# A change to a kernel

A Trainium2 kernel in Tile. Each change is traced through the code before it is run; then its result is given, and at the end why.

## The inputs

From the reference program:

~~~python
D_MODEL = 1024
BATCH = 1
SEQ = 1024
DEPTH = 1
HEAD_DIM = 64
MIX_WIDTH = D_MODEL
N_FOX_HEADS = MIX_WIDTH // (2 * HEAD_DIM)
N_SWA_HEADS = MIX_WIDTH // (2 * HEAD_DIM)
N_SWA_KV_HEADS = 2
SWA_GROUP = N_SWA_HEADS // N_SWA_KV_HEADS
WINDOW = 128
Q_BLOCK = 128
ROPE_THETA = 10000.0
N_MEM = 256
N_XATTN_HEADS = 4
XATTN_HEAD_DIM = D_MODEL // N_XATTN_HEADS
N_GROUPS = 4
EXPERTS_PER_GROUP = 8
N_EXPERTS = N_GROUPS * EXPERTS_PER_GROUP
TOP_K_IN_GROUP = 2
D_EXPERT = 512
ROW_BLOCK = 128
LN_EPS = 1e-5
FOX_W = N_FOX_HEADS * HEAD_DIM
SWA_Q_W = N_SWA_HEADS * HEAD_DIM
SWA_KV_W = N_SWA_KV_HEADS * HEAD_DIM
IN_SIZES = (FOX_W, FOX_W, FOX_W, N_FOX_HEADS, SWA_Q_W, SWA_KV_W, SWA_KV_W)
IN_PROJ_W = sum(IN_SIZES)
kernel_name = 'hybrid_fox_swa_sink_hmoe_deepnorm'
~~~

The reference program's inputs, by name, type and shape:

~~~text
x: float32 [1, 1024, 1024]
mem: float32 [1, 256, 1024]
positions: int32 [1, 1024]
w_in: float32 [1, 1024, 2312]
b_forget: float32 [1, 8]
sinks: float32 [1, 8]
w_mix_out: float32 [1, 1024, 1024]
ln_mix_g: float32 [1, 1024]
ln_mix_b: float32 [1, 1024]
w_xq: float32 [1, 1024, 1024]
w_xkv: float32 [1, 1024, 2048]
w_xout: float32 [1, 1024, 1024]
ln_x_g: float32 [1, 1024]
ln_x_b: float32 [1, 1024]
w_route_group: float32 [1, 1024, 4]
b_route_group: float32 [1, 4]
w_route_expert: float32 [1, 4, 1024, 8]
b_route_expert: float32 [1, 4, 8]
w_exp_gate: float32 [1, 32, 1024, 512]
w_exp_up: float32 [1, 32, 1024, 512]
w_exp_down: float32 [1, 32, 512, 1024]
ln_ffn_g: float32 [1, 1024]
ln_ffn_b: float32 [1, 1024]
~~~

## The kernel

This version passes the check below. Parts that the changes do not touch are left out, as marked.

~~~python
import math
from contextlib import ExitStack
import numpy as np
import concourse.bass as bass
import concourse.tile as tile
from concourse import mybir
from concourse._compat import with_exitstack
F32 = mybir.dt.float32
F32R = mybir.dt.float32r
BF16 = mybir.dt.bfloat16
I32 = mybir.dt.int32
U32 = mybir.dt.uint32
AF = mybir.ActivationFunctionType
OP = mybir.AluOpType
AX = mybir.AxisListType
P = 128
T = 1024
NT = T // P
D = 1024
ND = D // P
NEXP = 32
DE = 512
NEG = -1.0e30
ALPHA = 2.0 ** 0.25
EPS = 1e-5
GSC = 2.0 / ALPHA
SLOTS_A = 19
SLOTS = 27
CAPE = 1024
PRE = [6, 7, 8, 9, 10, 12, 16, 24]
WX = 32
RX = 17
NR = 7
COMB = [((1, 3), (3, 5), (5, 7), (7, 9)), ((1, 3), (3, 5), (5, 7), (7, 9)), ((1, 2), (2, 3), (3, 4), (4, 5)), ((0, 0), (1, 1))]
FAR = 1 << 20
LOWS = {"xl", "wol", "Al", "B0"}
LONG = {"xh", "xl", "woh", "wol", "Ah", "Al", "B0", "B1", "g2v", "b2v", "g1v", "b1v", "cs_", "cB", "rt", "fs", "zero", "wm"}
def f(ap):
    return ap.bitcast(F32)
def MANUAL(tc):
    return None
@with_exitstack
def layer(ctx, tc, xT, x, memT, pos, wqk, wv, wf, wsq, wskv, b_forget, sinks, w_out, g1, b1,
          wxkv, wxqT, wxo, g2, b2, gb2, wr, br, wgu, wd, g3, b3, invf, out, dbg=None):
    nc = tc.nc
    consts = ctx.enter_context(tc.tile_pool(name="consts", bufs=1))
    sm = ctx.enter_context(tc.tile_pool(name="small", bufs=2))
    dr = ctx.enter_context(tc.tile_pool(name="dr", bufs=1, space=bass.MemoryType.DRAM))
    pools = ExitStack()
    ps = pools.enter_context(tc.tile_pool(name="ps", bufs=1, space=bass.MemoryType.PSUM))
    psS = pools.enter_context(tc.tile_pool(name="psS", bufs=1, space=bass.MemoryType.PSUM))
    blk = ExitStack()
    s4p = ctx.enter_context(tc.tile_pool(name="s4", bufs=SLOTS))
    r0p = ctx.enter_context(tc.tile_pool(name="r0p", bufs=NR))
    s4a = pools.enter_context(tc.tile_pool(name="s4a", bufs=SLOTS_A - NR))
# ... lines 56 to 58 left out
    blk.enter_context(tc.block(schedule_with_timeline_sim=True))
    nlow = {}
    def s4(name, shape=(P, 1024), dt=F32):
        if name in LOWS:
            nlow[name] = nlow.get(name, 0) + 1
            if nlow[name] <= NR:
                return r0p.tile(list(shape), dt, tag="r0", name=name)
        if name in LONG:
            return s4a.tile(list(shape), dt, tag="s4a", name=name)
        return s4p.tile(list(shape), dt, tag="s4", name=name)
    def pw1(name, shape=(P, 512), dt=F32):
        return ps.tile(list(shape), dt, tag="w", name=name, bufs=4)
    def pS(name, shape=(P, 1024)):
        return psS.tile(list(shape), F32, tag="S", name=name, bufs=2)
    pav = pw1
    mm = nc.tensor.matmul
    def split(raw, hi, lo):
        nc.scalar.activation(hi, raw, AF.Copy)
        nc.vector.tensor_sub(lo, raw, f(hi))
    def mm3(o, ah, al, bh, bl, st, sp):
        mm(o, ah, bh, start=st, stop=False, skip_group_check=True)
        mm(o, ah, bl, start=False, stop=False, skip_group_check=True)
        mm(o, al, bh, start=False, stop=sp, skip_group_check=True)
    class Stream:
        def __init__(self, name, srcs, shape, ahead=2):
            self.name, self.srcs, self.shape, self.ahead = name, srcs, list(shape), ahead
            self.raw, self.hl = {}, {}
            self.nl = self.ns = 0
        def load(self, n):
            while self.nl < min(n, len(self.srcs)):
                r = s4(self.name + "r", self.shape)
                nc.sync.dma_start(r, self.srcs[self.nl])
                self.raw[self.nl] = r
                self.nl += 1
        def split(self, n):
            self.load(n)
            while self.ns < min(n, len(self.srcs)):
                hi, lo = s4(self.name + "h", self.shape, F32R), s4(self.name + "l", self.shape, F32R)
                split(self.raw.pop(self.ns), hi, lo)
                self.hl[self.ns] = (hi, lo)
                self.ns += 1
        def get(self, i, pre=1):
            self.split(i + 1)
            self.load(i + 1 + self.ahead)
            self.split(i + 1 + pre)
            return self.hl.pop(i)
    def weave(main, fill):
        for want in main:
            got = 0.0
            while got < want:
                c = next(fill, None)
                if c is None:
                    break
                got += c
    def drain(g):
        for _ in g:
            pass
    def bcast(name, src, pool=None, n=D, q=None):
        v_ = s4(name, (P, n)) if pool is None else pool.tile([P, n], F32, name=name)
        (q or nc.gpsimd).dma_start(v_, bass.AP(tensor=src.tensor, offset=src.offset, ap=[[0, P], [1, n]]))
        return v_
    oT_d = dr.tile([NT, P, ND, P], F32, name="oT_d")
    h1_d = dr.tile([T, D], F32, name="h1_d")
    h2_d = dr.tile([T, D], F32, name="h2_d")
    c_d = dr.tile([8, T], F32, name="c_d")
    y_d = dr.tile([2 * T, D], F32, name="y_d")
    xr, kvr = [], []
    wf_sb = consts.tile([P, ND, 32], F32, name="wf_sb")
    nc.vector.memset(wf_sb, 0.0)
    for k in range(ND):
        r, w = s4("xraw"), None
        xr.append(r)
        if k % 4 == 0:
            w = s4("wskvr", (P, 4, 256))
            kvr.append(w)
        if k == 0:
            for a in range(2):
                nc.sync.dma_start(r[:, 512 * a:512 * a + 512], xT[0][:, 512 * a:512 * a + 512])
                ks = slice(a, 1 + 3 * a)
                nc.sync.dma_start(w[:, ks], wskv[0][:, ks])
            continue
# ... lines 140 to 146 left out
    identF = consts.tile([P, P], F32, name="identF")
    nc.vector.tensor_scalar(identF, jp, 0.0, None, op0=OP.is_equal)
    identR = consts.tile([P, P], F32R, name="identR")
    nc.vector.tensor_copy(identR, identF)
    identB = consts.tile([P, P], BF16, name="identB")
    nc.vector.tensor_copy(identB, identF)
    low = consts.tile([P, P], BF16, name="low")
    nc.vector.tensor_scalar(low, jp, 0.0, None, op0=OP.is_gt)
    onesB = consts.tile([P, P], BF16, name="onesB")
    nc.vector.memset(onesB, 1.0)
    upto = consts.tile([P, P], F32, name="upto")
    nc.vector.tensor_scalar(upto, jp, 0.0, None, op0=OP.is_ge)
    onesF = consts.tile([P, P], F32, name="onesF")
    nc.vector.memset(onesF, 1.0)
    causal = consts.tile([P, P], BF16, name="causal")
    nc.vector.tensor_scalar(causal, jp, 0.0, -NEG, op0=OP.is_gt, op1=OP.mult)
    sel = consts.tile([P, 8], F32, name="sel")
# ... lines 164 to 166 left out
    SQ = Stream("wsq", [wsq[a] for a in range(4)], (P, 2, 512))
    WV = Stream("wv", [wv[h, a] for h in range(2) for a in range(2)],
                (P, 4, 256))
    QK = Stream("wqk", [wqk[i] for i in range(8)], (P, 8, P))
    WK = Stream("wk", [wxkv[c] for c in range(8)], (P, 8, P))
    WO = Stream("wo", [w_out[k] for k in range(ND)], (P, 1024))
    XQ = Stream("wxq", [wxqT[c] for c in range(8)], (P, 1024))
    WVm = Stream("wvm", [wxkv[8 + c] for c in range(8)], (P, 8, P))
    XO = Stream("wxo", [wxo[c] for c in range(8)], (P, 1024))
    ME = [Stream("mem", [memT[a] for a in range(2)], (P, 4, 256))
# ... lines 177 to 180 left out
    pi = consts.tile([P, NT], I32, name="pi")
    nc.gpsimd.dma_start(pi, pos)
    iv = consts.tile([P, 32], F32, name="iv")
    nc.gpsimd.dma_start(iv, bass.AP(tensor=invf.tensor, offset=invf.offset, ap=[[0, P], [1, 32]]))
    sinkB = consts.tile([P, 8], F32, name="sinkB")
    nc.gpsimd.dma_start(sinkB, bass.AP(tensor=sinks.tensor, offset=sinks.offset, ap=[[0, P], [1, 8]]))
    nsink = consts.tile([P, 8], F32, name="nsink")
    pf_ = consts.tile([P, NT], F32, name="pf_")
    def rotary():
# ... lines 190 to 205 left out
        sr = rt[:, 3]
        nc.vector.tensor_scalar(sr, rr, lim, -lim, op0=OP.min, op1=OP.max)
        nc.scalar.activation(sinT, sr, AF.Sin)
        nc.scalar.activation(sr, rr, AF.Sin, scale=0.5)
# ... lines 210 to 212 left out
    def masks():
        wm = s4("wm", (P, 2, 256))
        maskW, mask0 = wm[:, 0], wm[:, 1]
        nc.vector.tensor_scalar(maskW[:, 0:P], jp, 0.0, NEG, op0=OP.is_le, op1=OP.mult)
        nc.vector.tensor_scalar(maskW[:, P:], jp, 0.0, NEG, op0=OP.is_gt, op1=OP.mult)
        nc.vector.tensor_scalar(mask0[:, 0:P], jp, 0.0, NEG, op0=OP.is_gt, op1=OP.mult)
        nc.vector.memset(mask0[:, P:], NEG)
        return maskW, mask0
    KV = [pS("pkv", (P, 4, 256)) for _ in range(2)]
    pf = [pw1("pf") for _ in range(2)]
    xh, xl, wk_h, wk_l = [], [], [], []
    for k in range(ND):
        h_, l_ = s4("xh", dt=F32R), s4("xl", dt=F32R)
        xh.append(h_)
        xl.append(l_)
        if k % 4 == 0:
            w_h, w_l = s4("wskvh", (P, 4, 256), F32R), s4("wskvl", (P, 4, 256), F32R)
            wk_h.append(w_h)
            wk_l.append(w_l)
        if k == 0:
            for a in range(2):
                c, ks = slice(512 * a, 512 * a + 512), slice(a, 1 + 3 * a)
                split(xr[k][:, c], h_[:, c], l_[:, c])
                split(kvr[0][:, ks], w_h[:, ks], w_l[:, ks])
# ... lines 237 to 240 left out
        for t in range(NT):
            ts = slice(t * P, t * P + P)
            mm3(KV[t // 4][:, t % 4], h_[:, ts], l_[:, ts], wk_h[k // 4][:, k % 4], wk_l[k // 4][:, k % 4],
                k == 0 and t % 2 == 0, k == ND - 1)
# ... lines 245 to 258 left out
    KH = [s4("KH", dt=F32R) for _ in range(2)]
    KL = [s4("KL", dt=F32R) for _ in range(2)]
    Vs = s4("Vs", (P, NT, P))
    def rope_(o, z, n, t):
        t2 = s4("t2", (P, n, 2, 32))
        z4 = z.rearrange("p (h a d) -> p h a d", a=2, d=32)
        o4 = o.rearrange("p (h a d) -> p h a d", a=2, d=32)
        cb = cosT[:, t, None, :].to_broadcast([P, 2 * n, 32])
        sb = sinT[:, t, None, :].to_broadcast([P, n, 32])
        nc.vector.tensor_mul(o.rearrange("p (h d) -> p h d", d=32), z.rearrange("p (h d) -> p h d", d=32), cb)
        nc.vector.tensor_mul(t2[:, :, 0], z4[:, :, 1], sb)
        nc.vector.tensor_mul(t2[:, :, 1], z4[:, :, 0], sb)
        nc.gpsimd.tensor_sub(o4[:, :, 0], o4[:, :, 0], t2[:, :, 0])
        nc.gpsimd.tensor_add(o4[:, :, 1], o4[:, :, 1], t2[:, :, 1])
# ... lines 273 to 292 left out
    def k_flip(b, nk):
        ts = slice(4 * b * P, (4 * b + 4) * P)
        for a in range(4):
            pt = pw1("ptk", (P, 4, P), F32R)
            for t in range(4):
                nc.tensor.transpose(pt[:, t], nk[a // 2][:, t, a % 2].rearrange("p a d -> p (a d)"), identR)
            src = f(pt.rearrange("p t c -> p (t c)"))
            if a < 2:
                nc.vector.tensor_copy(KH[a][:, ts], src)
            else:
                nc.scalar.activation(KL[a - 2][:, ts], src, AF.Copy)
            yield
# ... lines 305 to 315 left out
        ns = s4("ns", (P, 8, 2, 64), F32R)
# ... lines 317 to 320 left out
    def q_flip(t):
        n2 = qst[t].rearrange("p h a d -> p h (a d)")
        qs_t = s4("qsw", (P, 8, P), F32R)
        for b in range(2):
            pt = pw1("ptq", (P, 4, P), F32R)
            for a in range(4):
                nc.tensor.transpose(pt[:, a], n2[:, 4 * b + a], identR)
            if b:
                nc.vector.tensor_copy(qs_t[:, 4:8], f(pt))
            else:
                nc.scalar.activation(qs_t[:, 0:4], f(pt), AF.Copy)
        qst[t] = qs_t
    V = {}
    def v_proj(half, t):
        if t % 4 == 0:
            V[half, t // 4] = s4("V", (P, 4, 256))
        pv = pw1("pv", (P, 256))
        ts = slice(t * P, t * P + P)
        for k in range(ND):
            h_, l_ = WV.hl[2 * half + k // 4]
            mm3(pv, xh[k][:, ts], xl[k][:, ts], h_[:, k % 4], l_[:, k % 4], k == 0, k == ND - 1)
            yield 328
        nc.scalar.activation(V[half, t // 4][:, t % 4], pv, AF.Copy)
    def swa_main():
        st = {}
        def score(t, g):
            if g == 0:
                q_flip(t)
            keys = slice(max(t - 1, 0) * P, max(t - 1, 0) * P + 256)
            S = pS("Ss", (P, 4, 256))
            for j in range(4):
                mm(S[:, j], qst[t][:, 4 * g + j], KH[g][:, keys], start=j % 2 == 0, stop=False,
                   skip_group_check=True)
                mm(S[:, j], qst[t][:, 4 * g + j], KL[g][:, keys], start=False, stop=True,
                   skip_group_check=True)
            st[t, g] = S
        def soft1(t, g):
            S = st[t, g]
            m_ = sm.tile([P, 4], F32, name="m_")
# ... lines 360 to 363 left out
            es = sm.tile([P, 4], F32, name="es")
            nc.vector.tensor_sub(es, m_, nsink[:, 4 * g:4 * g + 4])
            nc.scalar.activation(es, es, AF.Exp)
            l_ = sm.tile([P, 4], F32, name="l_")
# ... lines 368 to 372 left out
        def soft2(t, g):
            p_, l_, es = st[t, g]
            nc.vector.tensor_add(l_, l_, es)
            nc.vector.reciprocal(l_, l_)
            for j in range(4):
                nc.vector.tensor_scalar(p_[:, j], p_[:, j], l_[:, j:j + 1], None, op0=OP.mult)
        def flip(t, g):
            p_ = st[t, g][0]
            pw = s4("ptw", (P, 2, 512))
            for kb in range(2 if t else 1):
                pt = pw1("ptp", (P, 4, P))
                for j in range(4):
                    nc.tensor.transpose(pt[:, j], p_[:, j, kb * P:kb * P + P], identF)
                if kb:
                    nc.vector.tensor_copy(pw[:, kb], pt.rearrange("p a b -> p (a b)"))
                else:
                    nc.scalar.activation(pw[:, kb], pt.rearrange("p a b -> p (a b)"), AF.Copy)
            st[t, g] = pw
        def value(t):
            av = pw1("avs")
            nk = 2 if t else 1
            for kb in range(nk):
                for g in range(2):
                    mm(av[64 * g:64 * g + 64, :], Vs[:, max(t - 1, 0) + kb, 64 * g:64 * g + 64],
                       st[t, g][:, kb], start=kb == 0, stop=kb == nk - 1, skip_group_check=True)
            o_ = sm.tile([P, 4, P], F32, name="osw", tag="o2k")
            nc.scalar.activation(o_.rearrange("p a b -> p (a b)"), av, AF.Copy)
            nc.gpsimd.dma_start(oT_d[t][:, 4:8, :], o_)
# ... lines 401 to 416 left out
    def with_flips(g, f_):
        for n, c in enumerate(g):
            yield c
            if n % 2:
                next(f_, None)
# ... lines 422 to 462 left out
    def run_sums():
        lf, pre = fox_c
        pc_ = pw1("pcs", (P, 8 * NT))
        mm(pc_, upto, lf.rearrange("p h t -> p (h t)"), start=True, stop=False)
        mm(pc_, onesF, pre.rearrange("p h t -> p (h t)"), start=False, stop=True)
        cs1 = sm.tile([P, 8 * NT], F32, name="cs1")
        nc.vector.tensor_copy(cs1, pc_)
        pt = pw1("pcT", (8 * NT, P))
        nc.tensor.transpose(pt, cs1, identF)
        cs2 = sm.tile([8 * NT, P], F32, name="cs2")
        nc.vector.tensor_copy(cs2, pt)
        nc.gpsimd.dma_start(c_d.rearrange("h (t p) -> (h t) p", p=P), cs2)
    def fox_proj(p, res):
        QS = []
# ... lines 477 to 490 left out
        KS = [s4("KS", (P, T), F32R) for _ in range(2)]
# ... lines 492 to 504 left out
        CB = [bcast("cB", c_d[2 * p + h, :]) for h in range(2)]
        res.append((QS, KS, K2, CB))
    def fox_main(p, QS, KS, K2, CB, scale):
        st, PT = {}, {}
        def score(i, h):
# ... lines 510 to 512 left out
            S = pS("S")
# ... lines 514 to 523 left out
            m_ = sm.tile([P, 1], F32, name="fm")
# ... lines 525 to 527 left out
            l_ = sm.tile([P, 1], F32, name="fl")
            nc.scalar.activation(p_[:, 0:n], S[:, 0:n], AF.Exp, bias=m_, scale=-1.0, accum_out=l_)
            st[i, h] = (p_, l_)
        def soft2(i, h):
            n = (i + 1) * P
            p_, l_ = st[i, h]
            nc.vector.reciprocal(l_, l_)
            nc.vector.tensor_scalar(p_[:, 0:n], p_[:, 0:n], l_, None, op0=OP.mult)
# ... lines 536 to 551 left out
        def value(i2):
# ... lines 553 to 563 left out
            o_ = sm.tile([P, 2, P], F32, name="ofx", tag="o2k")
# ... lines 565 to 595 left out
    def fill2():
        yield from fill1()
        yield from fox_proj(0, res)
# ... lines 599 to 611 left out
    nhalf = consts.tile([P, 1], F32, name="nhalf")
    nc.vector.memset(nhalf, -0.5)
    def norm1(y, res_, o):
        nc.vector.scalar_tensor_tensor(o, res_, ALPHA, y, op0=OP.mult, op1=OP.add)
        st6 = sm.tile([P, 2, 6], F32, name="st6")
        for a in range(2):
            nc.vector.bn_stats(st6[:, a], o[:, a * 512:a * 512 + 512])
        mv = sm.tile([P, 2], F32, name="mv")
        nc.vector.bn_aggr(mv, st6)
        rs = sm.tile([P, 1], F32, name="rs")
        nc.gpsimd.tensor_scalar(rs, mv[:, 1:2], EPS, None, op0=OP.add)
        nc.gpsimd.tensor_tensor(rs, rs, nhalf, op=OP.pow)
        return mv, rs
    def norm2(t_, mv, rs, g, b, o):
        nc.vector.scalar_tensor_tensor(t_, t_, mv[:, 0:1], g, op0=OP.subtract, op1=OP.mult)
        nc.vector.scalar_tensor_tensor(o, t_, rs, b, op0=OP.mult, op1=OP.add)
# ... lines 628 to 630 left out
    def ld_o(t):
        if t < NT:
            raw_o[t] = s4("ot", (P, ND, P))
            nc.sync.dma_start(raw_o[t], oT_d[t])
    def ld_x(t):
        if t < NT:
            raw_x[t] = s4("xt")
            nc.sync.dma_start(raw_x[t], x[t * P:t * P + P, :])
    def sp_o(t):
        if t < NT:
            a, b = s4("oh", (P, ND, P), F32R), s4("ol", (P, ND, P), F32R)
            split(raw_o.pop(t), a, b)
            o_hl[t] = (a, b)
    h1T, h1s = {}, {}
    def h1_flip(t):
        h1 = h1s.pop(t)
        h1T[t] = s4("h1t", (P, ND, P))
        for n in range(2):
            pt = pw1("pth", (P, 4, P))
            for j in range(4):
                nc.tensor.transpose(pt[:, j], h1[:, (4 * n + j) * P:(4 * n + j + 1) * P], identF)
            if n:
                nc.vector.tensor_copy(h1T[t][:, 4:8], pt)
            else:
                nc.scalar.activation(h1T[t][:, 0:4], pt, AF.Copy)
    h1s2 = {}
    def h1_split(t):
        if t < NT:
            h1s2[t] = s4("h1h", (P, ND, P), F32R), s4("h1l", (P, ND, P), F32R)
            split(h1T.pop(t), *h1s2[t])
    XSPLIT = {6: 1, 7: 2}
# ... lines 662 to 710 left out
    for _ in range(7):
# ... lines 712 to 716 left out
    def x_flip(t):
        p8 = pxs.pop(t).rearrange("p a (c b) -> p (a c) b", b=P)
        th, tl = s4("Pxh", (P, 8, P), F32R), s4("Pxl", (P, 8, P), F32R)
        for n in range(2):
            pt = pw1("ptx", (P, 4, P))
            for j in range(4):
                nc.tensor.transpose(pt[:, j], p8[:, 4 * n + j], identF)
            split(pt, th[:, 4 * n:4 * n + 4], tl[:, 4 * n:4 * n + 4])
        pTx[t] = (th, tl)
    zero = s4("zero")
    nc.vector.memset(zero, 0.0)
    for t in range(NT):
# ... lines 729 to 732 left out
        S = pS("Sx", (P, 4, 256))
# ... lines 734 to 738 left out
        m_ = sm.tile([P, 4], F32, name="xm")
# ... lines 740 to 742 left out
        l_ = sm.tile([P, 4], F32, name="xl_")
# ... lines 744 to 750 left out
        if t == NT - 3:
            ME[1].load(2)
        if t == NT - 2:
            WVm.load(2)
            ME[1].split(2)
            WVm.split(1)
    Bh, Bl = {}, {}
    def b_main():
        m_ = [ME[1].get(0), ME[1].get(1)]
        for h in range(4):
            vh, vl = s4("vh", (P, 2, 256), F32R), s4("vl", (P, 2, 256), F32R)
            for c in range(2):
                hi, lo = WVm.get(2 * h + c)
                if c == 0:
                    XO.load(2 * h + 2)
                pk = pw1("pvm", (P, 256))
                for k in range(ND):
# ... lines 768 to 770 left out
                yield 2600
            ws = [XO.get(2 * h, pre=1), XO.get(2 * h + 1, pre=0)]
            for n in range(2):
                Bh[h, n], Bl[h, n] = s4(f"B{n}", (P, 2, 512), F32R), s4(f"B{n}", (P, 2, 512), F32R)
            for mb in range(2):
                ms = slice(mb * P, mb * P + P)
                for n in range(2):
                    cs = slice(n * 512, n * 512 + 512)
                    pb = pw1("pb")
                    for c in range(2):
# ... lines 781 to 792 left out
    gb_sb = consts.tile([P, 2, ND], F32, name="gb_sb")
    nc.gpsimd.dma_start(gb_sb, gb2)
    br40 = consts.tile([P, 40], F32, name="br40")
# ... lines 796 to 798 left out
    wg = consts.tile([P, ND, 80], F32, name="wg")
# ... lines 800 to 807 left out
    csn = consts.tile([P, 40], F32, name="csn")
    nc.vector.tensor_scalar(csn, pgb[:, 0:40], -1.0, None, op0=OP.mult)
    nc.vector.tensor_add(br40, br40, pgb[:, 40:80])
    i36 = consts.tile([P, 36], I32, name="i36")
    nc.gpsimd.iota(i36, pattern=[[1, 36]], base=0, channel_multiplier=0)
    base = consts.tile([P, 36], F32, name="base")
    nc.vector.tensor_scalar(base[:, 0:4], i36[:, 0:4], 1024.0, None, op0=OP.mult)
    nc.vector.tensor_scalar(base[:, 4:36], i36[:, 4:36], -4.0, 1024.0, op0=OP.add, op1=OP.mult)
    tok = consts.tile([P, NT], I32, name="tok")
    nc.gpsimd.iota(tok, pattern=[[P, NT]], base=0, channel_multiplier=1)
    M36 = consts.tile([P, NT, 36], BF16, name="M36")
    Mc = consts.tile([P, NT + 1, 36], BF16, name="Mc")
    nc.vector.memset(Mc[:, 0], 0.0)
    prow = consts.tile([P, NT, 8], I32, name="prow")
# ... lines 822 to 824 left out
    asg = consts.tile([P, NT, 2, 2], I32, name="asg")
# ... lines 826 to 829 left out
    rec_d = dr.tile([NEXP * CAPE, 2], I32, name="rec_d")
    grec_d = dr.tile([32 * T, 8], I32, name="grec_d")
# ... lines 832 to 835 left out
    io_i = consts.tile([P, P], I32, name="io_i")
    nc.gpsimd.iota(io_i, pattern=[[1, P]], base=1, channel_multiplier=0)
    io1 = consts.tile([P, P], BF16, name="io1")
    nc.vector.tensor_copy(io1, io_i)
    tokc = consts.tile([P, NT, 2], BF16, name="tokc")
# ... lines 841 to 844 left out
    acc2 = consts.tile([P, 2, 2], F32, name="acc2")
    nc.vector.memset(acc2, 0.0)
    xg2 = []
    def first_rows():
        ig = consts.tile([P, 2], I32, name="ig")
        nc.vector.scalar_tensor_tensor(ig, acc2[:, :, 1], float(P), acc2[:, :, 0], op0=OP.mult, op1=OP.add)
        for c in range(2):
            x_ = s4("xg")
            i_ = nc.gpsimd.indirect_dma_start(
                out=x_, out_offset=None, in_=h2_d,
                in_offset=bass.IndirectOffsetOnAxis(ap=ig[:, c:c + 1], axis=0))
            xg2.append((x_, i_.ins.name))
    lgt = consts.tile([P, 2, 40], F32, name="lgt")
    oh2 = [consts.tile([P, 2, 64], F32, name=f"oh2{a}") for a in "ab"]
    for o_ in oh2:
        nc.vector.memset(o_, 0.0)
    io32 = consts.tile([P, 32], F32, name="io32")
    nc.vector.tensor_copy(io32, i36[:, 0:32])
    rts = {}
    def route_a(t, pl):
# ... lines 865 to 868 left out
        m8 = sm.tile([P, 2, 8], F32, name="m8")
        i8 = sm.tile([P, 2, 8], U32, name="i8")
        q_ = sm.tile([P, 8], F32, name="rq")
        nc.vector.max(m8[:, 0], lg[:, 0:8])
        nc.vector.max_index(i8[:, 0], m8[:, 0], lg[:, 0:8])
        goh = sm.tile([P, 4], F32, name="goh")
        nc.vector.tensor_tensor(goh, io32[:, 0:4], i8[:, 0, 0:1].to_broadcast([P, 4]), op=OP.not_equal)
        el = sm.tile([P, 32], F32, name="el")
        nc.vector.scalar_tensor_tensor(el.rearrange("p (g e) -> p g e", e=8),
                                       goh[:, :, None].to_broadcast([P, 4, 8]), NEG,
                                       lg[:, 8:40].rearrange("p (g e) -> p g e", e=8),
                                       op0=OP.mult, op1=OP.add)
        nc.vector.max(m8[:, 1], el)
        nc.vector.max_index(i8[:, 1], m8[:, 1], el)
        oh12 = oh2[t % 2][:, :, 0:32]
# ... lines 884 to 891 left out
        _, _, m8, q_ = rts[t][:4]
# ... lines 893 to 904 left out
    def route_b(t, first=False):
# ... lines 906 to 908 left out
        vs = sm.tile([P, 2], F32, name="vs")
        nc.vector.scalar_tensor_tensor(vs, pr[:, 4:6], 1.0, M36[:, t, 4:6], op0=OP.add, op1=OP.mult)
        oh = sm.tile([P, 2, P], BF16, name="oh")
        nc.vector.tensor_tensor(oh, io1[:, None, :].to_broadcast([P, 2, P]),
                                vs[:, :, None].to_broadcast([P, 2, P]), op=OP.is_equal)
        rk = sm.tile([P, 36], F32, name="rk")
        rts[t] += (rk, oh)
        if first:
            rows2(t)
            first_rows()
            gates_(t)
        nc.vector.tensor_add(rk, pr, base)
    def rows2(t):
        oh = rts[t][-1]
        po = pav("po", (P, 2, 2))
        for c in range(2):
            mm(po[:, c], oh[:, c], tokc[:, t], start=True, stop=True)
        nc.vector.tensor_add(acc2, acc2, po)
    def route_c(t):
        if t < NT - 1:
            rows2(t)
        goh, oh12, _, _, rk, _ = rts.pop(t)
        nc.vector.tensor_mul(oh12, oh12, rk[:, None, 4:36].to_broadcast([P, 2, 32]))
        with nc.allow_low_precision(reason="a whole number below 2^24 and zeros"):
            nc.vector.tensor_reduce(prow[:, t, 1:3], oh12, axis=AX.X, op=OP.add)
        new = []
        for c in (1, 2):
            new.append(nc.gpsimd.indirect_dma_start(
                out=rec_d, out_offset=bass.IndirectOffsetOnAxis(ap=prow[:, t, c:c + 1], axis=0),
                in_=asg[:, t, c - 1], in_offset=None))
        gp = sm.tile([P, 3], I32, name="gp")
        o_ = oh2[t % 2]
        nc.vector.tensor_mul(o_[:, 0, 39:64:8], goh, rk[:, 0:4])
        with nc.allow_low_precision(reason="a whole number below 2^24 and zeros"):
            nc.vector.tensor_reduce(gp[:, 0:1], o_[:, :, 7:64:8], axis=AX.XY, op=OP.add)
        nc.vector.tensor_scalar(gp[:, 1:2], gp[:, 0:1], P - 1, 3,
                                op0=OP.bitwise_and, op1=OP.logical_shift_left)
        nc.vector.tensor_scalar(gp[:, 2:3], gp[:, 0:1], 7, 7,
                                op0=OP.logical_shift_right, op1=OP.bitwise_and)
        nc.vector.tensor_scalar(gp[:, 0:1], gp[:, 0:1], 31 * T, None, op0=OP.bitwise_and)
        nc.vector.tensor_tensor(gp[:, 0:1], gp[:, 0:1], gp[:, 1:2], op=OP.bitwise_or)
        nc.vector.tensor_tensor(gp[:, 0:1], gp[:, 0:1], gp[:, 2:3], op=OP.bitwise_or)
        new.append(nc.gpsimd.indirect_dma_start(
            out=grec_d, out_offset=bass.IndirectOffsetOnAxis(ap=gp[:, 0:1], axis=0),
            in_=prow[:, t, :], in_offset=None))
        for i_ in new:
            for j_ in scat:
                tc.declare_no_dep(i_.ins, j_.ins, reason="distinct slots")
            scat.append(i_)
    order = list(range(4))
    for g in range(3):
        for k in range(4):
            order += [8 * g + 4 + k, 8 * g + 8 + k]
    order = order[:20] + [20, 21, 24, 22, 23] + list(range(25, 32))
    order = order[:20] + [20, 21, 24, 22, 25, 26, 27, 28, 29, 30, 23, 31]
    assert sorted(order) == list(range(NEXP)) and order[-1] == NEXP - 1
    WG = {}
    def ld_w(e, ks, q=None, alloc=s4):
        if e < NEXP:
            for k in ks:
                w_ = alloc("wgu" if k < ND else "wd")
                i_ = (q or nc.sync).dma_start(w_, wgu[e, k * P:k * P + P].rearrange("p a c -> p (a c)") if k < ND
                                       else wd[e, (k - ND) * P:(k - ND + 1) * P])
                if (e, k) == (order[PRE[-1] // 12], PRE[-1] % 12):
                    tc.add_manual_dep(i_.ins, xg2[1][1], mybir.DependencyInfo(
                        mybir.DependencyClass.Sync, mybir.DependencyReason.DATA), reason="order")
                WG[e, k] = w_
    todo = [(s, k) for s in range(NEXP) for k in range(12)]
    def r0_(name):
        return r0p.tile([P, 1024], F32, tag="r0", name=name)
    def ld_ws(n):
        while NEXP * 12 - len(todo) < n and todo:
            s, k = todo.pop(0)
            i = 12 * s + k - RX
            if 0 <= i < 3 * (NR + SLOTS) and i % (NR + SLOTS) < NR:
                ld_w(order[s], [k], alloc=r0_)
            else:
                ld_w(order[s], [k])
    hrs = {}
    def ld_h1(t):
        if t < NT:
            hrs[t] = s4("hr")
            nc.sync.dma_start(hrs[t], h1_d[t * P:t * P + P, :])
    uT, stats = {}, {}
    def u_flip(t, n):
        u = nst[t][0]
        if n == 0:
            uT[t] = s4("uT", (P, ND, P))
        pt = pw1("pt2", (P, 4, P))
        for j in range(4):
            nc.tensor.transpose(pt[:, j], u[:, (4 * n + j) * P:(4 * n + j + 1) * P], identF)
        nc.scalar.activation(uT[t][:, 4 * n:4 * n + 4], pt, AF.Copy)
    def logits(t):
        pl = pw1("pl", (P, 40))
        u = uT.pop(t)
        for k in range(ND):
            mm(pl, u[:, k], wg[:, k, 0:40], start=k == 0, stop=k == ND - 1)
        return pl
    HALF = [slice(0, 512), slice(512, 1024)]
    nst = {}
    def norm_pre(t, py, a):
        c = HALF[a]
        if a == 0:
            nst[t] = s4("h2"), sm.tile([P, 2, 6], F32, name="st6")
        h2, st6 = nst[t]
        nc.vector.scalar_tensor_tensor(h2[:, c], hrs[t][:, c], ALPHA, py[a], op0=OP.mult, op1=OP.add)
        nc.vector.bn_stats(st6[:, a], h2[:, c])
    def norm_stats(t):
        hrs.pop(t)
        mv = sm.tile([P, 2], F32, name="mv")
        nc.vector.bn_aggr(mv, nst[t][1])
        rs = sm.tile([P, 1], F32, name="rs")
        nc.gpsimd.tensor_scalar(rs, mv[:, 1:2], EPS, None, op0=OP.add)
        nc.gpsimd.tensor_tensor(rs, rs, nhalf, op=OP.pow)
        stats[t] = mv, rs
    def norm_post(t):
        h2 = nst.pop(t)[0]
        mv, rs = stats[t]
        for c in HALF:
            nc.vector.scalar_tensor_tensor(h2[:, c], h2[:, c], mv[:, 0:1], g2v[:, c], op0=OP.subtract, op1=OP.mult)
        for c in HALF:
            nc.vector.scalar_tensor_tensor(h2[:, c], h2[:, c], rs, b2v[:, c], op0=OP.mult, op1=OP.add)
        (nc.gpsimd if t < NT - 1 else nc.scalar).dma_start(h2_d[t * P:t * P + P, :], h2)
# ... lines 1032 to 1034 left out
    for t in range(NT):
        th, tl = pTx.pop(t)
        py = [pS("py2")[:, 0:512] for _ in range(2)]
        ld_h1(t + 1)
        for n in range(2):
            c = HALF[n]
            for k in range(8):
                mm3(py[n], th[:, k], tl[:, k], Bh[k // 2, n][:, k % 2], Bl[k // 2, n][:, k % 2], k == 0, k == 7)
                if (n, k) == (0, 1) and t > 0:
                    u_flip(t - 1, 1)
                    norm_post(t - 1)
                if (n, k) == (0, 3) and t > 0:
                    route_a(t - 1, logits(t - 1))
                    gates_(t - 1)
                if (n, k) == (1, 0):
                    norm_pre(t, py, 0)
                if (n, k) == (1, 2) and t > 0:
                    route_b(t - 1)
                if (n, k) == (1, 3):
                    u_flip(t, 0)
                if (n, k) == (1, 4) and t > 0:
                    route_c(t - 1)
                if (n, k) == (1, 5) and t + 1 < NT:
                    x_flip(t + 1)
        norm_pre(t, py, 1)
# ... lines 1060 to 1071 left out
    route_a(NT - 1, logits(NT - 1))
    route_b(NT - 1, first=True)
    route_c(NT - 1)
    pc = pw1("pc", (P, 36))
    mm(pc, onesB, Mc[:, NT], start=True, stop=True)
    cnt = consts.tile([P, 36], I32, name="cnt")
    nc.vector.tensor_copy(cnt, pc)
    cls = consts.tile([1, NEXP + 1], I32, name="cls")
    nc.vector.tensor_scalar(cls[:, 0:NEXP], cnt[0:1, 4:36], 1, 0, op0=OP.subtract, op1=OP.max)
    nc.vector.tensor_scalar(cls[:, 0:NEXP], cls[:, 0:NEXP], 2 * P - 1, None, op0=OP.min)
    nc.vector.tensor_scalar(cls[:, 0:NEXP], cls[:, 0:NEXP], 5, None, op0=OP.arith_shift_right)
    ov = sm.tile([1, 2], F32, name="ov")
    nc.vector.tensor_reduce(ov[:, 0:1], pc[0:1, 4:36], axis=AX.X, op=OP.max)
    nc.vector.tensor_reduce(ov[:, 1:2], pc[0:1, 0:3], axis=AX.X, op=OP.max)
    nc.vector.scalar_tensor_tensor(cls[:, NEXP:NEXP + 1], ov[:, 0:1], 2.0, ov[:, 1:2], op0=OP.mult, op1=OP.max)
    tail.close()
    blk.close()
    pools.close()
    m4p = ctx.enter_context(tc.tile_pool(name="m4", bufs=1, reuse_waits="tile"))
    psm = ctx.enter_context(tc.tile_pool(name="psm", bufs=1, space=bass.MemoryType.PSUM, reuse_waits="tile"))
    def pm(name, shape, bufs):
        return psm.tile(list(shape), F32, tag=name, name=name, bufs=bufs)
    def m4(name, tag, bufs, shape=(P, 1024), dt=F32):
        return m4p.tile(list(shape), dt, tag=tag, name=name, bufs=bufs)
    kinds = {k_: n for n, k_ in enumerate(
        [("t", r0) for r0 in (0, 64, 96, 128, 160, 192)] + [("y", 0), ("y", P)])}
    gkinds = {k_: n for n, k_ in enumerate((a, r0) for a in "AB" for r0 in (0, 64, P, P + 64))}
    ri = m4("ri", "xo", 1, (NEXP, 2, 2 * P, 2), I32)
    nc.gpsimd.dma_start(ri[:, 0].rearrange("p c o -> p (c o)"),
# ... lines 1101 to 1106 left out
    idx = consts.tile([P, len(kinds), NEXP], I32, name="idx")
    gts = consts.tile([P, 8, NEXP], I32, name="gts")
    ra, rg = rt_[:, 0], rt_[:, 1]
    for q in range(4):
        rows = slice(32 * q, 32 * q + 32)
        for k0, k1, b0 in ((0, 1, 0), (1, 6, 2)) if q == 0 else ((0, 1, 1), (5, 6, 7)) if q == 1 else ():
            nc.vector.tensor_scalar(idx[rows, k0:k1], ra[:, b0:b0 + k1 - k0], 1, None, op0=OP.arith_shift_right)
# ... lines 1114 to 1116 left out
    def ix(key, e):
        return idx[:, kinds[key], e:e + 1]
    def gx(key, e):
        return gts[:, gkinds[key], e:e + 1].bitcast(F32)
    ET = mybir.EngineType
    def free(i_, keys):
        for k_ in keys:
            tc.declare_no_dep(i_.ins, group=k_, reason="distinct rows")
    def gather(dst, src, ix_, lim):
        return nc.gpsimd.indirect_dma_start(
            out=dst, out_offset=None, in_=src, in_offset=bass.IndirectOffsetOnAxis(ap=ix_, axis=0),
            bounds_check=lim, oob_is_err=False)
    def xp(xg, xt_, r0, n, part):
        rows = slice(r0, r0 + n)
        pt = pm("w", (P, 4, n), 4)
        for j in range(4):
            c = 4 * part + j
            nc.tensor.transpose(pt[:, j], xg[rows, c * P:c * P + P], identF[rows, rows])
        dst = xt_[:, 4 * part:4 * part + 4, rows]
        if part:
            nc.vector.tensor_copy(dst, pt)
        else:
            nc.scalar.activation(dst, pt, AF.Copy)
    class Unit:
        def __init__(self, R, e, gate, xrow, r0, y):
            self.R, self.e, self.gate, self.xrow, self.r0, self.y = R, e, gate, xrow, r0, y
        def up(self, xt_, r0, k):
            R, e = self.R, self.e
# ... lines 1145 to 1157 left out
        def flip(self):
            nb = 2 if self.R == 64 else 1
            pt = pm("w", (P, nb, P), 4)
            for c in range(nb):
                nc.tensor.transpose(pt[:, c], self.a[:, c * P:c * P + P], identF)
            self.aT = m4("aT", "aT", 2, (P, nb, P))
            nc.scalar.activation(self.aT, pt, AF.Copy)
        def down(self):
            R, e = self.R, self.e
            n = P // R
            w = D // n
            self.py = py = pm("pyd", (P, w), 2)
            for c in range(4):
                lt = self.aT[:, c % 2, 64 * (c // 2):64 * (c // 2) + 64] if R == 64 else \
                    self.aT[:, 0, 32 * c:32 * c + 32]
                for h in range(n):
                    mm(py[R * h:R * h + R], lt, WG[e, ND + c][:, h * w:h * w + w],
                       start=c == 0, stop=c == 3, skip_group_check=True)
        def store(self):
            R, e = self.R, self.e
            n = P // R
            w = D // n
            to = slice(self.r0, self.r0 + R)
            for h in range(n):
                rows, c = slice(R * h, R * h + R), slice(h * w, h * w + w)
                nc.vector.scalar_tensor_tensor(self.y[to, c], self.py[rows], self.gate[rows], self.xrow[to, c],
                                               op0=OP.mult, op1=OP.add)
    def scatter(e, y, dst):
        i_ = nc.gpsimd.indirect_dma_start(
            out=y_d, out_offset=bass.IndirectOffsetOnAxis(ap=dst, axis=0),
            in_=y, in_offset=None, bounds_check=2 * T - 1, oob_is_err=False)
        free(i_, [f"y{g}" for g in range(4)] + [f"c{g}" for g in range(4) if g != e // 8])
        tc.add_to_no_dep_group(f"y{e // 8}", i_.ins)
    PEN, ACT_, DVE_, POOL = ET.PE, ET.Activation, ET.DVE, ET.Pool
    EW = [PEN, ACT_, DVE_, POOL]
    gra = m4("gra", "gra", 1, (P, 5, 8, 8), I32)
    cb = {}
    def gra_load(a, b, to, q):
        q.dma_start(gra[:, to:to + b - a].rearrange("p g j c -> p g (j c)"),
                    grec_d.rearrange("(g p j) c -> p g (j c)", p=P, j=8)[:, a:b])
    fi = consts.tile([P, 2, 2, 4], I32, name="fi")
    own = idx[:, kinds["y", 0]:kinds["y", 0] + 2, 7:NEXP:8]
    nc.vector.tensor_scalar(fi[:, 0], own, 1, None, op0=OP.arith_shift_right)
    nc.vector.tensor_scalar(fi[:, 1], own, 1, None, op0=OP.bitwise_xor)
    def fx(n, b, e):
        return fi[:, n, b, e // 8:e // 8 + 1]
    def y_gather(r_, ix_, g):
        i_ = gather(r_, y_d, ix_, 2 * T - 1)
        free(i_, [f"y{a}" for a in range(4) if a != g])
        tc.add_to_no_dep_group(f"c{g}", i_.ins)
    def comb_load(g, j, row=None):
        cb[g, j] = r0, r1 = [r0_(n) for n in ("r0", "r1")]
        gr = gra[:, g if row is None else row, j]
        for r_, c in ((r0, 5), (r1, 6)):
            y_gather(r_, gr[:, c:c + 1], g)
    def ln(t_):
        n = t_.shape[0]
        st6 = sm.tile([P, 2, 6], F32, name="st6")
        for a in range(2):
            nc.vector.bn_stats(st6[0:n, a], t_[:, a * 512:a * 512 + 512])
        mv = sm.tile([P, 2], F32, name="mv")
        nc.vector.bn_aggr(mv[0:n], st6[0:n])
        return mv[0:n]
    def ln_out(t_, mv, o_, ix_, again=False):
        n = t_.shape[0]
        rs = sm.tile([P, 1], F32, name="rs")[0:n]
        nc.gpsimd.tensor_scalar(rs, mv[:, 1:2], EPS * GSC * GSC, None, op0=OP.add)
        nc.gpsimd.tensor_tensor(rs, rs, nhalf[0:n], op=OP.pow)
        norm2(t_, mv, rs, g3v[0:n], b3v[0:n], o_)
        i_ = nc.gpsimd.indirect_dma_start(
            out=out, out_offset=bass.IndirectOffsetOnAxis(ap=ix_, axis=0),
            in_=o_, in_offset=None, bounds_check=T - 1, oob_is_err=False)
        if not again:
            free(i_, ["out"])
            tc.add_to_no_dep_group("out", i_.ins)
    def comb_a(g, j):
        r0, r1 = cb[g, j]
        nc.vector.tensor_add(r0, r0, r1)
        cb[g, j] = r0, r1, ln(r0)
    def comb_b(g, j, row=None):
        r0, r1, mv = cb.pop((g, j))
        ln_out(r0, mv, r1, gra[:, g if row is None else row, j, 0:1], row is not None)
    def comb_ab(g, j):
        comb_a(g, j)
        comb_b(g, j)
    CE = [ET.DVE, ET.Pool, ET.Activation]
    def comb_rest(g, j0, n_g):
        for j in range(j0, 9):
            if j < 8:
                when(n_g > j * P if j > j0 else None, comb_load, g, j)
            if j > j0:
                when(n_g > (j - 1) * P if j - 1 > j0 else None, comb_ab, g, j - 1)
    def when(cond, fn, *a):
        if cond is None:
            fn(*a)
        else:
            with tc.If(cond):
                fn(*a)
    def block(e, n_e, j):
        iw = sm.tile([P, 4, 2], I32, name="iw")
        r0 = e * CAPE + j * P
# ... lines 1259 to 1270 left out
        for u in range(2):
            with tc.If(n_e > j * P + 64 * u):
                un = Unit(64, e, iw[:, 2 + u, 1:2].bitcast(F32), xo, 64 * u, y_)
                for k in range(ND):
# ... lines 1275 to 1279 left out
    def overflow():
        for e in range(NEXP):
            n_e = nc.values_load(cnt[0:1, 4 + e:5 + e], engines=EW, min_val=0, max_val=T)
            with tc.If(n_e > 2 * P):
                ld_w(e, range(12), nc.gpsimd)
                for j in range(0 if e % 8 == 7 else 2, T // P):
                    with tc.If(n_e > j * P):
                        block(e, n_e, j)
        for g in range(4):
            for row, c in ((g, g), (4, 4 + 8 * g + 7)):
# ... lines 1290 to 1292 left out
                for j in range(8):
                    with tc.If(n_g > j * P):
                        comb_load(g, j, row)
                        comb_a(g, j)
                        comb_b(g, j, row)
    xgs, xts, ns = {}, {}, {}
    def ld_g(s):
        if s < NEXP:
            e = order[s]
            ns[s] = nc.values_load(cnt[0:1, 4 + e:5 + e], engines=[POOL], min_val=0, max_val=T)
            if s < 2:
                xgs[s] = xg2[s][0]
                return
            xgs[s] = m4("xg", "xg", 3)
            gather(xgs[s][0:64], h2_d, idx[0:64, kinds["t", 0], e:e + 1], T - 1)
            with tc.If(ns[s] > 64):
                gather(xgs[s][64:96], h2_d, ix(("t", 64), e)[0:32], T - 1)
                with tc.If(ns[s] > 96):
                    gather(xgs[s][96:128], h2_d, ix(("t", 96), e)[0:32], T - 1)
    def nxt(s, part):
        if s < NEXP:
            xp(xgs[s], xts[s], 0, 64, part)
    def units(s, c):
        e = order[s]
        n = c // 2 + 1
        Rs = [64] * (n - 1) + [64 if c % 2 else 32]
        ks = [("A" if R == 64 else "B", 64 * i) for i, R in enumerate(Rs)]
        ys = [m4("y_", "y_", 2) for _ in range(0, n, 2)]
        us = [Unit(R, e, gx(k_, e), xgs[s] if i < 2 else xos[s], 64 * (i % 2), ys[i // 2])
              for i, (R, k_) in enumerate(zip(Rs, ks))]
        xo_ = m4("xoT", "xoT", 1, (P, ND, P)) if n > 2 else None
        src = [(xts[s], 0), (xts[s], 64), (xo_, 0), (xo_, 64)]
        def down(u):
            i = us.index(u)
            b, rows = i // 2, slice(0, 64 * (i % 2) + u.R)
            if e % 8 == 7:
                r_, to = fr[s][b], slice(u.r0, u.r0 + u.R)
                nc.vector.tensor_add(r_[to], r_[to], u.xrow[to])
                u.xrow = r_
            u.down()
            u.store()
            if i % 2 or i == n - 1:
                if e % 8 == 7:
                    y_ = ys[b][rows]
                    ln_out(y_, ln(y_), r_[rows], fx(0, b, e)[rows])
                else:
                    scatter(e, ys[b][rows], ix(("y", P * b), e)[rows])
        for b in range(0, n, 2):
            ws = us[b:b + 2]
            if b:
                down(us[0])
                us[1].flip()
                for part in range(2):
                    xp(xos[s], xo_, 0, sum(Rs[2:]), part)
            for j in range(ND + 4 * len(ws) - 4):
                for i, u in enumerate(ws):
                    k = j - 4 * i
                    if 0 <= k < ND:
                        u.up(*src[b + i], k)
                        if u is us[-1] and n > 1 and k in (3, 5):
                            nxt(s + 1, k // 4)
                if j < 2 and n > 1 and b == 0:
                    xp(xgs[s], xts[s], 64, Rs[1], j)
                if j == 2 and b and n == 4:
                    down(us[1])
                if j == 9:
                    ws[0].flip()
        if n > 1:
            down(us[-2])
        else:
            nxt(s + 1, 0)
            nxt(s + 1, 1)
        us[-1].flip()
        down(us[-1])
    xos = {}
    fr = {}
    def ld_fr(s):
        if s < NEXP and order[s] % 8 == 7:
            e = order[s]
            assert not any(a // 8 == e // 8 for a in order[s - 1:s] + order[s + 1:])
            fr[s] = [r0_("fr") for _ in range(2)]
            y_gather(fr[s][0], fx(1, 0, e), e // 8)
            with tc.If(ns[s] > P):
                y_gather(fr[s][1], fx(1, 1, e), e // 8)
    def step(s):
        e = order[s]
        if s + 1 < NEXP:
            xts[s + 1] = m4("xgT", "xgT", 2, (P, ND, P))
        xos[s] = m4("xo", "xo", 1)
        with tc.If(ns[s] > P):
            gather(xos[s][0:32], h2_d, ix(("t", P), e)[0:32], T - 1)
            with tc.If(ns[s] > P + 32):
                gather(xos[s][32:64], h2_d, ix(("t", P + 32), e)[0:32], T - 1)
                with tc.If(ns[s] > P + 64):
                    gather(xos[s][64:128], h2_d, ix(("t", P + 64), e)[0:64], T - 1)
        cl = nc.values_load(cls[0:1, e:e + 1], engines=EW, min_val=0, max_val=7)
        for c in tc.Switch({q: cl for q in EW}, 8):
            units(s, c)
    first, last, ng = {}, {}, {}
    def at(d, s, *job):
        d.setdefault(s, []).append(job)
    for g, ds in enumerate(COMB):
        s0 = max(order.index(8 * g + k) for k in range(7)) + 1
        for j, (d0, d1) in enumerate(ds):
            at(first, s0 + d0, "load", g, j)
            at(last, s0 + d1, "ab", g, j)
    def jobs(d, s):
        for kind, g, j in d.get(s, ()):
            if g not in ng:
                ng[g] = nc.values_load(cnt[0:1, g:g + 1], engines=CE, min_val=0, max_val=T)
            fn = {"load": comb_load, "ab": comb_ab}[kind]
            when(ng[g] > j * P, fn, g, j)
    ctx.enter_context(tc.manual_schedule())
    ld_g(0)
    ld_g(1)
    ld_ws(WX)
    g3v, b3v = bcast("g3v", g3, m4p, q=nc.sync), bcast("b3v", b3, m4p, q=nc.sync)
    gra_load(0, 4, 0, nc.sync)
    xts[0] = m4("xgT", "xgT", 2, (P, ND, P))
    nxt(0, 0)
    nxt(0, 1)
    ld_ws(36)
    for s in range(NEXP):
        ld_g(s + 2)
        jobs(first, s)
        ld_fr(s + 1)
        step(s)
        ld_ws(12 * (s + 4))
        jobs(last, s)
    for s in range(NEXP, NEXP + 4):
        jobs(first, s)
        jobs(last, s)
    when(ng[3] > 2 * P, comb_rest, 3, 2, ng[3])
    ov = nc.values_load(cls[0:1, NEXP:NEXP + 1], engines=EW, min_val=0, max_val=2 * T)
    with tc.If(ov > 4 * P):
        overflow()
_INVF = (10000.0 ** (-np.arange(32, dtype=np.float64) / 32)).astype(np.float32)
def layout(i):
# ... lines 1431 to 1439 left out
    for j in range(4):
        for g in range(2):
            r = 512 + (g * 4 + j) * 64
            rows.append(wo[r:r + 64])
    wo = np.concatenate(rows).reshape(8, 128, 1024)
    wre = a(i["w_route_expert"])[0]
# ... lines 1446 to 1462 left out
def kernel(**inputs):
# ... lines 1464 to 1469 left out
    for name, v in layout(inputs).items():
        v = np.ascontiguousarray(v)
        arrays[f"in_{name}_dram"] = v
        args.append(nc.dram_tensor(f"in_{name}_dram", v.shape, _mybir.dt.from_np(v.dtype), kind="ExternalInput").ap())
    out = nc.dram_tensor("out_0_dram", (1024, 1024), _mybir.dt.float32, kind="ExternalOutput").ap()
    with _tile.TileContext(nc) as tc:
        layer(tc, *args, out)
    r = _run(nc, [arrays], core_ids=[0])
    return r.results[0]["out_0_dram"].reshape(1, 1024, 1024)
~~~

## The check

Each version is built for the chip and then run in the instruction-level simulator with its race detector on. The run must end, and the outputs must be finite and agree with the reference within bounds. A version can fail by a data race, a semaphore race, a deadlock, NaN or inf, wrong values, a read of memory that it has not written, or a refusal by the build. The simulator fills memory that was never written with NaN and refuses most reads of bytes that still belong to an earlier tile. Tile gives a tile its slot at its first write; tiles of one tag take their slots in the order in which the code first writes them, while other ready work may be reordered; a deadlock over slots is found when the kernel is built.

## Change 1, to the kernel above

~~~diff
--- before.py
+++ after.py
@@ -31,7 +31,8 @@
 WX = 32
 RX = 17
 NR = 7
-COMB = [((1, 3), (3, 5), (5, 7), (7, 9)), ((1, 3), (3, 5), (5, 7), (7, 9)), ((1, 2), (2, 3), (3, 4), (4, 5)), ((0, 0), (1, 1))]
+COMB = [((10, 12), (12, 14), (14, 16), (16, 18)), ((18, 20), (19, 21), (20, 22), (21, 23)),
+        ((25, 26), (26, 27), (27, 28), (28, 29)), ((30, 31), (31, 32))]
 FAR = 1 << 20
 LOWS = {"xl", "wol", "Al", "B0"}
 LONG = {"xh", "xl", "woh", "wol", "Ah", "Al", "B0", "B1", "g2v", "b2v", "g1v", "b1v", "cs_", "cB", "rt", "fs", "zero", "wm"}
@@ -955,12 +956,8 @@
             for j_ in scat:
                 tc.declare_no_dep(i_.ins, j_.ins, reason="distinct slots")
             scat.append(i_)
-    order = list(range(4))
-    for g in range(3):
-        for k in range(4):
-            order += [8 * g + 4 + k, 8 * g + 8 + k]
-    order = order[:20] + [20, 21, 24, 22, 23] + list(range(25, 32))
-    order = order[:20] + [20, 21, 24, 22, 25, 26, 27, 28, 29, 30, 23, 31]
+    order = [0, 1, 2, 3, 4, 8, 5, 9, 6, 10, 7, 11, 12, 16, 13, 17, 14, 18, 19, 20, 24, 21, 25, 22, 26, 23,
+             27, 28, 29, 30, 15, 31]
     assert sorted(order) == list(range(NEXP)) and order[-1] == NEXP - 1
     WG = {}
     def ld_w(e, ks, q=None, alloc=s4):
@@ -1321,12 +1318,16 @@
         us = [Unit(R, e, gx(k_, e), xgs[s] if i < 2 else xos[s], 64 * (i % 2), ys[i // 2])
               for i, (R, k_) in enumerate(zip(Rs, ks))]
         xo_ = m4("xoT", "xoT", 1, (P, ND, P)) if n > 2 else None
+        rs_ = [fr.get(s)]
+        if e % 8 == 7 and n > 2:
+            rs_.append(r0_("fr"))
+            y_gather(rs_[1], fx(1, 1, e), e // 8)
         src = [(xts[s], 0), (xts[s], 64), (xo_, 0), (xo_, 64)]
         def down(u):
             i = us.index(u)
             b, rows = i // 2, slice(0, 64 * (i % 2) + u.R)
             if e % 8 == 7:
-                r_, to = fr[s][b], slice(u.r0, u.r0 + u.R)
+                r_, to = rs_[b], slice(u.r0, u.r0 + u.R)
                 nc.vector.tensor_add(r_[to], r_[to], u.xrow[to])
                 u.xrow = r_
             u.down()
@@ -1370,10 +1371,8 @@
         if s < NEXP and order[s] % 8 == 7:
             e = order[s]
             assert not any(a // 8 == e // 8 for a in order[s - 1:s] + order[s + 1:])
-            fr[s] = [r0_("fr") for _ in range(2)]
-            y_gather(fr[s][0], fx(1, 0, e), e // 8)
-            with tc.If(ns[s] > P):
-                y_gather(fr[s][1], fx(1, 1, e), e // 8)
+            fr[s] = r0_("fr")
+            y_gather(fr[s], fx(1, 0, e), e // 8)
     def step(s):
         e = order[s]
         if s + 1 < NEXP:
@@ -1392,10 +1391,10 @@
     def at(d, s, *job):
         d.setdefault(s, []).append(job)
     for g, ds in enumerate(COMB):
-        s0 = max(order.index(8 * g + k) for k in range(7)) + 1
-        for j, (d0, d1) in enumerate(ds):
-            at(first, s0 + d0, "load", g, j)
-            at(last, s0 + d1, "ab", g, j)
+        assert ds[0][0] > max(order.index(8 * g + k) for k in range(7))
+        for j, (s0, s1) in enumerate(ds):
+            at(first, s0, "load", g, j)
+            at(last, s1, "ab", g, j)
     def jobs(d, s):
         for kind, g, j in d.get(s, ()):
             if g not in ng:
~~~

### Trace

1. The diff, hunk by hunk.
 - `COMB` changes from offsets after the group's end to absolute steps. It fixes when `comb_load` takes two `r0` tiles and when `comb_ab` releases them.
 - `order` is a new literal list. It indexes weights, gathers and the Switch values.
 - `units` gains `rs_`. For e % 8 == 7 and n > 2, a case of the Switch allocates one `r0` tile and issues a `y_gather` on Pool.
 - `down` reads `rs_[b]` in place of `fr[s][b]`.
 - `ld_fr` takes one `r0` tile instead of two and loses its `tc.If`.
 - The `COMB` loop uses absolute steps and gains an assert.

2. Is `order` a permutation ending in 31? The positions are 0:0, 1:1, 2:2, 3:3, 4:4, 5:8, 6:5, 7:9, 8:6, 9:10, 10:7, 11:11, 12:12, 13:16, 14:13, 15:17, 16:14, 17:18, 18:19, 19:20, 20:24, 21:21, 22:25, 23:22, 24:26, 25:23, 26:27, 27:28, 28:29, 29:30, 30:15, 31:31. All 32 experts occur once, so the assert holds. `first_rows` fetches the rows of ranks from `M36[:, t, 4:6]`, which are experts 0 and 1. `order[0]` and `order[1]` are still those. The manual dependency names `order[24 // 12]`, expert 2, as before.

3. Do the build-time asserts hold? Over experts 8g..8g+6 the last positions are 8 (expert 6), 16 (14), 23 (22) and 29 (30). The first loads are 10, 18, 25 and 30, each strictly greater. In `ld_fr`, expert 7 at 10 has neighbours 10 and 11 (group 1). Expert 23 at 25 has 26 and 27 (group 3). Expert 15 at 30 has 30 and 31 (group 3). Expert 31 at 31 has only 15 before it. No assert fires.

4. Does any gather read `y_d` before its writer? `ld_fr(s + 1)` runs in iteration s before `step(s)`. For expert 7 that is iteration 9, and the last group-0 scatter is in step 8. For 23 it is iteration 24 after step 23; for 15, iteration 29 after step 16; for 31, iteration 30 after step 29. `y_gather` drops only the dependencies on `y{a}` with `a != g`, so the wait on its own group's scatters stays. The new gather in the case comes later still and goes through the same function. Combine rows for group 1 are loaded at 18, long before expert 15 at 30. Expert 15 writes no `y_d` row in the main path: `if e % 8 == 7` leads to `ln_out`, and its tokens take the partner's row through `fi[:, 1]`, own ^ 1. `out` rows therefore remain distinct.

5. Does the case condition match the removed `tc.If(ns[s] > P)`? `cls` is min(max(cnt - 1, 0), 255) >> 5. Count 128 gives 3, n = 2; count 129 gives 4, n = 3. So n > 2 is exactly count > 128. `rs_[b]` with b = 1 needs i >= 2, hence n >= 3, and the list then has two entries. For other experts `fr.get(s)` is None and is never indexed by `down`.

6. Who writes the bytes that `r_[to]` reads? The gather covers all 128 rows of `rs_[1]` with `fx(1, 1, e)`, the same index column and bound as the removed gather. Out-of-range rows are skipped as with `rs_[0]`; their results go to `fx(0, b, e)`, whose shifted index is bounded by T - 1. What fills unused records is in left-out lines; this change does not alter it. The tile is added to by DVE, read by `store`, overwritten as `o_`, then scattered, all inside the same case.

7. Slots of `r0`, seven in all. Weights use it for i = 0..6, 34..40 and 68..74, so the last is n = 91, expert step 7. Those tiles are consumed before iteration 9's first `fr`.
 - Iteration 10: `fr` 1, combine (0,0) 2, plus one per case: 4 live.
 - Iteration 12: loads precede `jobs(last, 12)`, so 4 live.
 - Iteration 20: (1,0), (1,1), (1,2) are live together: 6. Iteration 21: 6 again, since (1,0) went at 20. No `fr` lives there; the next is taken in iteration 24, after the last combine at 23.
 - Iteration 25: 1 + 2 + 1 = 4.
 - Iteration 30: `fr` for 15, combine (3,0), `fr` for 31, one per case: 1 + 2 + 1 + 1 = 5.
 - Iteration 31: 1 + 2 + 2 + 1 = 6.
 The tightest is 6 of 7.

8. Could the four cases c = 4..7 hold four tiles at once? Then iteration 30 would need 8 and iteration 31 would need 9, a deadlock. In the same function `xoT` has `bufs=1` and is allocated in each of those four cases for every expert; `y_` has two slots and up to two tiles per case. Those could not be built unless a tile last used in one case is free for the next. The question is closed for m4. r0p lacks `reuse_waits="tile"`, but `sm`, also without it, is allocated with two buffers in every case through `ln`. So the ordinary kind of pool gets the same treatment.

9. Could slots instead go round a strict ring? Then `fr` = 0, (0,0) = 1, 2, cases = 3..6, and (0,1) at iteration 12 would want slot 1 before `comb_ab(0, 0)` frees it, with both on Pool: a deadlock. Slots are, however, handed out from the free pool at first write, so an unreleased slot is passed over and three others are free. This remains the main residual doubt, since the old sequence would also fit a ring.

10. Is the gather legal where it stands? It is an indirect DMA on Pool from DRAM to SBUF, and POOL is among the Switch engines `EW`. `scatter` already issues the same kind there. The Trainium skill says that a DMA which reads what an earlier one wrote must wait on its completion semaphore; the retained `y{g}` dependency gives that wait. The DVE add on `r_` follows as a tracked read after the DMA's write.

11. Are all jobs executed? (3,1) ends at 32, and the loop over 32..35 runs `jobs(last, 32)`. `ng[3]` is loaded at 30, before `comb_rest`. Groups 0 to 2 still have four blocks and group 3 two, so coverage is unchanged. `comb_rest` begins after (3,1) is released.

12. Weighing: asserts, data order, conditions and row coverage close. The riskiest new access is the case-local `y_gather(rs_[1], fx(1, 1, e), e // 8)` into an `r0` slot. It is closed by the peak of 6 live tiles, the per-case release shown by `xoT`, and the kept dependency on the own group's scatters. If anything fails it should be a slot deadlock at build. The forecast is a pass.

Verdict before the run: it passes the check (chance of passing: 75 in 100).

### Result

The version deadlocked.

~~~text
DeadlockException: Deadlock detected!
Tile fr_44076 (needed by I-43672, BassTileSwitchBlock from kernel.py::1388) is waiting for a slot of tag 'r0' of pool 'r0p' (bufs=7); only 4 of that tag's slots are held (by fr_42485, fr_43641, r0_43633, r1_43634), but this control-flow block can't start until as many are free as its body uses.
If the tiles on a line above must be live at the same time, raise bufs= for their tag or give some of them another tag.
  line 1474, in kernel: with _tile.TileContext(nc) as tc:
~~~

## Trying a fix

The message says that the Switch block cannot start: tag `r0` has 7 slots and 4 are held, so 3 are free. The held ones fit iteration 30: `fr_42485` (expert 15), `r0_43633` and `r1_43634` (combine (3, 0)), and `fr_43641` (expert 31). `units(s, c)` runs for all eight cases. The added `rs_.append(r0_("fr"))` acts where `c // 2 + 1 > 2`, in cases 4 to 7, so the body uses four tiles and asks for four free slots. Step 8 dismissed this total of 8. Iteration 31 holds five before its Switch and would fail too. A repair can supply one second tile for all cases, still taken only in the expert's own step. `step`, just before the Switch, does that; more slots or a new tag would cost space.

~~~diff
--- before.py
+++ after.py
@@ -1319,8 +1319,5 @@
               for i, (R, k_) in enumerate(zip(Rs, ks))]
         xo_ = m4("xoT", "xoT", 1, (P, ND, P)) if n > 2 else None
-        rs_ = [fr.get(s)]
-        if e % 8 == 7 and n > 2:
-            rs_.append(r0_("fr"))
-            y_gather(rs_[1], fx(1, 1, e), e // 8)
+        rs_ = fr.get(s)
         src = [(xts[s], 0), (xts[s], 64), (xo_, 0), (xo_, 64)]
         def down(u):
@@ -1385,4 +1382,8 @@
                 with tc.If(ns[s] > P + 64):
                     gather(xos[s][64:128], h2_d, ix(("t", P + 64), e)[0:64], T - 1)
+        if e % 8 == 7:
+            fr[s] = [fr[s], r0_("fr")]
+            with tc.If(ns[s] > P):
+                y_gather(fr[s][1], fx(1, 1, e), e // 8)
         cl = nc.values_load(cls[0:1, e:e + 1], engines=EW, min_val=0, max_val=7)
         for c in tc.Switch({q: cl for q in EW}, 8):
~~~

The Switch body no longer takes an `r0` slot, and the new `tc.If` needs one. The live totals are 4 in iterations 10 and 25, 5 in iteration 30 and 6 in iteration 31, against 7 slots. A tile written in an `If` and read in the Switch already occurred in the kernel before the change. The own-group dependencies stay. The remaining risk is a fault in the new order or combine steps that the deadlock hid; a pass is likely. Chance of passing: 85 in 100.

The patched version passed the check.

The run confirms that the Switch block can start once its cases allocate no `r0` tile, and that the new order and combine steps pass the check; the patched version was not run on a chip. The patch cures the fault. It gives up the case-local allocation: the second tile is now taken before the Switch in every step with `e % 8 == 7`, and only its gather stays conditional. No other printed place needs mending.

## Why change 1 failed

The rule that decides the case comes from the message: here the Switch block starts only when as many `r0` slots are free as its body allocates tiles of that tag. For a Switch that body is counted over its cases, although only one of them runs. Before the change `ld_fr` took both `fr` tiles outside any case, so the Switch itself asked for no `r0` slot.

On a chip. The build stops while the instructions are being ordered, so no program exists and nothing reaches a chip.

The trace in hindsight. Step 8 went wrong. It asked "Could the four cases c = 4..7 hold four tiles at once?" and worked out the right totals. It then closed the question by analogy with `xoT`, whose pool carries `reuse_waits="tile"`, and with `sm`. That both build within one or two buffers shows that those tags get by there. It does not show that a block may start with fewer `r0` slots free than its body names. `r0p` differs in use: tiles made outside the Switch hold its slots across the block.

Step 7 therefore counts one tile per Switch. With four, iterations 10 and 25 come to 3 + 4 = 7 and just fit, iteration 30 comes to 4 + 4 = 8 and iteration 31 to 5 + 4 = 9, so "The tightest is 6 of 7" is false for this version. It holds for the patched version, which takes one tile before the Switch.

Step 9 gave the cases four slots in turn, "cases = 3..6", but only under a supposed ring, which was not the fault. Step 12 rests on both errors when it calls the access closed by "the peak of 6 live tiles, the per-case release shown by `xoT`". The failure it named as the one to expect, a slot deadlock at build, is the one that came.

To carry over. When a tile allocation moves into the cases of a `tc.Switch` and other tiles of its tag, which the block does not use, are held across the block, add one slot for each tile of the tag that each case allocates to those already held when the block starts, and compare the sum with `bufs`. Do not infer a smaller need from another pool with different holders or reuse settings.
